# A change to a kernel

A Trainium2 kernel in raw Bass. Each change is traced through the code before it is run; then its result is given, and at the end why.

## The inputs

From the reference program:

~~~python
D_MODEL = 1024
BATCH = 1
SEQ = 1024
DEPTH = 1
DEC_BATCH = 8
DEC_SEQ = 1
PAST_LEN = 1024
PAGE_SIZE = 128
MIX_WIDTH = D_MODEL
HEAD_DIM = 64
CONV_A_WIDTH = MIX_WIDTH // 4
CONV_A_KERNEL = 31
H_DELTA = (3 * MIX_WIDTH) // (8 * HEAD_DIM)
H_FOX = (3 * MIX_WIDTH) // (8 * HEAD_DIM)
DELTA_WIDTH = H_DELTA * HEAD_DIM
FOX_WIDTH = H_FOX * HEAD_DIM
SHORT_CONV = 4
DELTA_CHUNK = 64
Q_BLOCK = 128
FORGET_BIAS_INIT = 2.0
D_FF = ((-(-8 * D_MODEL // 3) + 255) // 256) * 256
SPLITS = [
    CONV_A_WIDTH,
    2 * CONV_A_WIDTH,
    2 * CONV_A_WIDTH + 3 * DELTA_WIDTH,
    2 * CONV_A_WIDTH + 4 * DELTA_WIDTH,
    2 * CONV_A_WIDTH + 4 * DELTA_WIDTH + H_DELTA,
    2 * CONV_A_WIDTH + 4 * DELTA_WIDTH + 2 * H_DELTA,
    2 * CONV_A_WIDTH + 4 * DELTA_WIDTH + 2 * H_DELTA + 3 * FOX_WIDTH,
]
N_IN = SPLITS[-1] + H_FOX
kernel_name = 'hymba_conformer_gdn_fox_step'
~~~

The reference program's inputs, by name, type and shape:

~~~text
x_prompt: float32 [1, 1024, 1024]
x_sample: float32 [8, 1, 1024]
cache_k: float32 [1, 80, 128, 6, 64]
cache_v: float32 [1, 80, 128, 6, 64]
cache_logf: float32 [1, 80, 128, 6]
page_table: int32 [8, 8]
state_conv_a: float32 [1, 8, 30, 256]
state_conv_b: float32 [1, 8, 3, 1152]
state_delta: float32 [1, 8, 6, 64, 64]
w_in: float32 [1, 1024, 3218]
conv_a_w: float32 [1, 31, 256]
conv_a_b: float32 [1, 256]
ln_a_g: float32 [1, 256]
ln_a_b: float32 [1, 256]
conv_b_w: float32 [1, 4, 1152]
a_log: float32 [1, 6]
dt_bias: float32 [1, 6]
norm_b_g: float32 [1, 64]
f_bias: float32 [1, 6]
w_out: float32 [1, 1024, 1024]
g_pre_mix: float32 [1, 1024]
g_post_mix: float32 [1, 1024]
g_pre_ffn: float32 [1, 1024]
g_post_ffn: float32 [1, 1024]
w_gate: float32 [1, 1024, 2816]
w_up: float32 [1, 1024, 2816]
w_down: float32 [1, 2816, 1024]
~~~

## The kernel

This version passes the check below. Parts that the changes do not touch are left out, as marked.

~~~python
from contextlib import ExitStack
import concourse.bass as bass
import numpy as np
from concourse import mybir
F32 = mybir.dt.float32
F32R = mybir.dt.float32r
I32 = mybir.dt.int32
ALU = mybir.AluOpType
ACT = mybir.ActivationFunctionType
AX_X = mybir.AxisListType.X
P = 128
D = 1024
SEQ = 1024
# ... lines 14 to 22 left out
PAIRS = H // 2
# ... lines 24 to 29 left out
NC = SEQ // P
# ... lines 31 to 41 left out
T_A, T_GATE, T_QB, T_KB, T_VB, T_Z, T_QC, T_KC = 0, 2, 4, 7, 10, 13, 16, 19
# ... lines 43 to 174 left out
def load_bias(eng, m, h, to, signal):
    line = m.c_dram[h * NC:(h + 1) * NC].rearrange("t p -> (t p)").unsqueeze(0)
    eng.dma_start(to[:], line.to_broadcast([P, SEQ])).then_inc(signal, 16)
class RowNorm:
# ... lines 179 to 185 left out
    def square(self, act, src, junk, c, n):
# ... lines 187 to 237 left out
def load_norm_rows(nc, m, h_hi, h_lo):
    with Phase(nc) as ctx:
# ... lines 240 to 258 left out
        ps = ctx.enter_context(nc.psum_tensor("ps_rows", [P, 4, 512], F32))
# ... lines 260 to 267 left out
        with nc.Block() as block:
# ... lines 269 to 319 left out
            def _(act):
                def square(c):
# ... lines 322 to 442 left out
def project_and_convolve(nc, m, h_hi, h_lo, begun):
    with Phase(nc) as ctx:
# ... lines 445 to 450 left out
        N = len(order)
# ... lines 452 to 575 left out
        def wait_emptied(eng, n):
            count = len([i for i in range(n + 1) if on_dve(i) == on_dve(n)])
            eng.wait_ge(emptied_dve if on_dve(n) else emptied_act, count)
# ... lines 579 to 583 left out
        with nc.Block() as block:
# ... lines 585 to 662 left out
            def _(pe):
                def fill(n):
# ... lines 665 to 708 left out
                    elif kind == "k_rows":
                        j, b0 = what
                        wait_taken(pe, KEYS[j])
                        for c in range(4):
                            last = pe.transpose(bank[:, c * P:(c + 1) * P],
                                                m.proj[:, T_KC + j, (4 * b0 + c) * P:(4 * b0 + c + 1) * P], m.ident[:])
# ... lines 715 to 759 left out
                    elif kind == "gram":
                        b, = what
                        wait_emptied(pe, number["spread", 2 * PAIRS - 1, NG - 1])
                        for i in range(PAIRS):
                            for e in range(2):
                                rows, cols = slice(e * HD, (e + 1) * HD), slice(b * HD, (b + 1) * HD)
                                into = bank[rows, i * P:(i + 1) * P].rearrange("p (k t) -> p k t", k=2)
                                last = pe.matmul(into, m.proj[rows, T_KB + i, cols],
                                                 m.proj[rows, T_QB + i:T_KB + i + 1:T_KB - T_QB, cols], start=True,
                                                 stop=True)
                    elif kind == "own_k":
                        wait_taken(pe, KEYS[2])
                        for j in range(PAIRS):
                            last = pe.transpose(bank[0:NS, j * P:(j + 1) * P], m.proj[:, T_KC + j, SEQ:T], m.ident[:])
                    elif kind == "own_q":
                        wait_taken(pe, QUERIES[2])
                        for j in range(PAIRS):
                            last = pe.transpose(bank[0:NS, j * P:(j + 1) * P], m.proj[:, T_QC + j, SEQ:T], m.ident[:])
# ... lines 778 to 783 left out
                for s in range(N):
# ... lines 785 to 788 left out
                    for k in range(KD):
# ... lines 790 to 795 left out
                        for what in slots.get((s, k), ()):
                            fill(number[what])
            @block.scalar
            def _(act):
# ... lines 800 to 804 left out
                def take(s):
                    act.wait_ge(multiplied, s + 1)
                    t = order[s]
                    to, bank = grouped(u[:, t] if t < T_GATE else m.proj[:, t]), main[s % 2][:, :, 0:TG]
# ... lines 809 to 814 left out
                def silu(j):
                    act.wait_ge(b_conv, j + 1)
                    act.activation(m.proj[:, T_QB + j], m.proj[:, T_QB + j], ACT.Silu).then_inc(silu_done, 1)
                    if j < 6:
# ... lines 819 to 823 left out
                        act.activation(sq[j % 2][:], m.proj[:, T_QB + j], ACT.Square).then_inc(squared, 1)
                def empty(*what):
                    n = number[what]
                    act.wait_ge(filled, n + 1)
                    return side[n % 2]
                def out_rows(j, b0):
                    bank = empty("k_rows", j, b0)
# ... lines 831 to 841 left out
                def conv_rows(g):
                    bank = empty("b_rows", g)
# ... lines 844 to 853 left out
                act.copy(m.fs_v_cols[:].rearrange("p m b -> p (m b)"), empty("own_v")[:, 0:PAIRS * NS]).then_inc(
                    emptied_act, 1)
                act.copy(sa[:].rearrange("p j b w -> p (j b w)"), empty("state_a")[:, 0:480]).then_inc(emptied_act, 1)
                act.copy(sb[:].rearrange("p j b w -> p (j b w)"), empty("state_b")[:, 0:216]).then_inc(emptied_act, 1)
                for s in range(1, N):
# ... lines 859 to 875 left out
                    if s == 5:
                        act.wait_ge(gates_done, 1)
                        act.copy(a_rows[:], empty("a_rows")[0:KA - 1 + NS, 0:CA]).then_inc(emptied_act, 1)
                    if s - 1 in CONV:
                        silu(s - 1 - CONV[0])
                    if s == 8:
                        act.copy(flat(m.fs_logf[:]), empty("page_bias")[:, 0:NS * NPAGE * H]).then_inc(emptied_act, 1)
# ... lines 883 to 894 left out
                    if s == 16:
                        act.activation(m.exps[:].rearrange("p k c n -> p (k c n)"), empty("cums")[:, 0:3 * NC * H],
                                       ACT.Exp).then_inc(cum_exps, 1)
                        act.mul(neg_c[:], empty("c_sum")[:, 0:NC * H].rearrange("p (t h) -> p h t", h=H), -1.0 / SCALE).then_inc(
                            emptied_act, 1)
                    if s == 17:
                        act.mul(m.fs_q_rows[:], empty("own_q")[0:NS, 0:DW], SCALE).then_inc(emptied_act, 1)
                        out_rows(0, 0)
                        out_rows(0, 1)
                        act.copy(cum_rows[:].rearrange("p k t -> p (k t)"), empty("c_rows")[0:H * NC, 0:3 * P]).then_inc(
# ... lines 905 to 911 left out
                    if s == 19:
                        act.activation(root_a[:], empty("a_sums")[0:NG * 32, 0:TG], ACT.Sqrt, scale=1.0 / CA,
# ... lines 914 to 919 left out
                    if s == 20:
                        act.wait_ge(k_stored[0], 16 * PAIRS)
                        act.copy(own_k_rows[:], empty("own_k")[0:NS, 0:DW]).then_inc(emptied_act, 1)
# ... lines 923 to 925 left out
                    if s == 21:
                        act.copy(m.fs_own_all[:], empty("own")[:, 0:NS * H]).then_inc(emptied_act, 1)
# ... lines 928 to 934 left out
            def _(dve):
# ... lines 936 to 938 left out
                done = [0]
# ... lines 940 to 947 left out
                def tap_some(count):
                    for tap, j in taps[done[0]:done[0] + count]:
                        weight = m.cols_a[:, CONV_A_W + 2 * tap + j:CONV_A_W + 2 * tap + j + 1]
                        if tap == 0:
                            dve.wait_ge(zeroed, 1)
                            dve.wait_ge(u_done, j + 1)
                            one = dve.tensor_scalar(gate[:, j, 0:SEQ], pad[:, j, 0:SEQ], weight,
                                                    m.cols_a[:, CONV_A_B + j:CONV_A_B + j + 1], ALU.mult, ALU.add)
                        else:
                            dve.wait_ge(a_conv, last_of[j])
                            one = dve.scalar_tensor_tensor(out=gate[:, j, 0:SEQ], in0=pad[:, j, tap:tap + SEQ],
                                                           scalar=weight, in1=gate[:, j, 0:SEQ], op0=ALU.mult, op1=ALU.add)
                        one.then_inc(a_conv, 1)
                        done[0] += 1
                        last_of[j] = done[0]
                def conv(s):
                    j = s - CONV[0]
                    ps, tile = main[s % 2], m.proj[:, T_QB + j]
# ... lines 966 to 971 left out
                    dve.tensor_copy(raw_b[:, j], ps[:, 2, SEQ - KB + 1 - 2 * TG:TG]).then_inc(b_raw, 1)
# ... lines 973 to 980 left out
                    last = dve.scalar_tensor_tensor(out=tile[:, SEQ:T], in0=ps[:, 2, SEQ - 2 * TG:TG], scalar=w_b(j, 3),
                                                    in1=part_b[:, j * NS:(j + 1) * NS], op0=ALU.mult, op1=ALU.add)
                    last.then_inc(b_conv, 1)
                def empty(*what):
                    n = number[what]
                    dve.wait_ge(filled, n + 1)
                    return side[n % 2]
                def sums(j):
                    bank = empty("sums", j)[0:NG * 32, 0:TG]
# ... lines 990 to 1009 left out
                def normalise(n):
                    j, g = divmod(n, NG)
                    part_of = m.proj[:, T_QB + j, group(g)]
                    dve.scalar_tensor_tensor(out=part_of, in0=part_of, scalar=SCALE if j < 3 else 1.0,
                                             in1=empty("spread", j, g)[:, 0:TG], op0=ALU.mult, op1=ALU.mult).then_inc(
# ... lines 1015 to 1021 left out
                dve.sem_inc(args, 1)
                dve.wait_ge(exps, 3)
                step(dve.tensor_scalar(ww[:], e[:], 1.0, None, ALU.add))
                dve.sem_inc(ones, 1)
# ... lines 1026 to 1036 left out
                dve.sem_inc(gates_done, 1)
# ... lines 1038 to 1044 left out
                for s in range(1, N):
# ... lines 1046 to 1049 left out
                    if s == 4:
                        widen(1)
                        for j in range(2):
# ... lines 1053 to 1055 left out
                            step(dve.scalar_tensor_tensor(out=part[:], in0=u[:, j, SEQ:T], scalar=w_a(j, KA - 1),
                                                          in1=part[:], op0=ALU.mult, op1=ALU.add))
                            dve.tensor_scalar(gate[:, j, SEQ:T], part[:], m.cols_a[:, CONV_A_B + j:CONV_A_B + j + 1],
# ... lines 1059 to 1061 left out
                    if s == 18:
                        for g in range(NG):
                            bank = empty("mean", g)
# ... lines 1065 to 1070 left out
                            dve.sem_inc(emptied_dve, 1)
                    if s == 20:
                        for g in range(NG):
                            bank = empty("a_spread", g)
# ... lines 1075 to 1078 left out
                            dve.sem_inc(emptied_dve, 1)
# ... lines 1080 to 1084 left out
                    if s == 16:
                        dve.tensor_copy(m.gb[:].rearrange("p k c b i -> p (k c b i)"), empty("gates")[:, 0:2 * NC * H]).then_inc(
# ... lines 1087 to 1117 left out
                    elif s in (16, 17):
                        tap_some(4)
                        assert s == 16 or done[0] == 2 * KA, done
                        if s == 16:
                            dve.wait_ge(cum_exps, 1)
                            dve.tensor_copy(m.cums[:].rearrange("p c n -> p (c n)"), empty("cums")[:, 0:NC * H]).then_inc(
# ... lines 1124 to 1134 left out
                    if s == 19:
                        sums_a = empty("a_sums")[0:NG * 32, 0:TG]
# ... lines 1137 to 1153 left out
                    if s == 21:
                        dve.wait_ge(first_scaled, 1)
                        dve.wait_ge(multiplied, s)
                        for n in range(2):
                            products = empty("gram", n)[:, 0:PAIRS * P].rearrange("p (i k t) -> p i k t", i=PAIRS, k=2)
# ... lines 1159 to 1164 left out
                            dve.sem_inc(emptied_dve, 1)
# ... lines 1166 to 1168 left out
def delta_rule(nc, m):
    with Phase(nc) as ctx:
# ... lines 1171 to 1190 left out
        kd = [put(f"kd{n}", tile) for n in range(2)]
        ke = put("ke", tile)
        vb = put("vb", tile)
        u = put("u", tile)
        neg_w = put("neg_w", tile)
        v_new = put("v_new", [P, PAIRS, HD])
        q_rows = put("q_rows", [P, DW])
        q_hl = put("q_hl", [P, DW], F32R)
        rows = [m.first_rows, m.d_second_rows]
        ps = ctx.enter_context(nc.psum_tensor("dl_ps", [P, 8, 512], F32))
        heads = lambda b: ps[:, b, 0:W].rearrange("p (n t) -> p n t", n=2 * PAIRS)
        stage = (4, 5)
        update, out = 6, 7
        half = lambda e: slice(e * HD, (e + 1) * HD)
        LEVELS = 5
        PIECES = ((0, 3), (3, 6), (6, 8))
        pair_up = [(n, e) for n in range(2 * PAIRS) for e in range(2)]
        names = ("state_zero", "keep_ready", "qd_ready", "diff_added", "gram_done", "rows_done", "uw_done", "ws_done", "s_done",
                 "o_done", "q_spread", "q_exp_done", "decay_done", "u_copied", "w_copied", "o_copied", "q_copied",
                 "beta_decayed", "lt_done", "qk_done", "ke_done", "kd_done", "vb_done", "v_new_done", "s_added", "keys_used",
                 "first_masked", "tt_init", "q_zeroed", "q_high", "q_low")
        (state_zero, keep_ready, qd_ready, diff_added, gram_done, rows_done, uw_done, ws_done, s_done,
# ... lines 1213 to 1215 left out
        bias_masked, first_scored, first_maxed, first_exps, logf_added = semaphores(
            nc, ctx, *["dl_" + n for n in ("bias_masked", "first_scored", "first_maxed", "first_exps", "logf_added")])
        first_scores = lambda e: ps[:, 2 * e:2 * e + 2].rearrange("p b n -> p (b n)")
# ... lines 1219 to 1229 left out
        with nc.Block() as block:
# ... lines 1231 to 1252 left out
            def _(act):
# ... lines 1254 to 1284 left out
                act.sem_inc(decay_done, 1)
                act.sem_inc(q_exp_done, 1)
                act.wait_ge(q_zeroed, 1)
                act.copy(q_hl[0:NS], m.fs_q_rows[:]).then_inc(q_high, 1)
                for new, lo, hi, done in rounds():
# ... lines 1290 to 1302 left out
                    if done == NC - 1:
                        for e in range(2):
                            act.wait_ge(first_maxed, e + 1)
                            act.activation(m.first_x[e][:], m.first_x[e][:], ACT.Exp, bias=m.neg_max[:, 0, e:e + 1], scale=-1.0,
                                           accum_out=m.total[:, 0, e:e + 1]).then_inc(first_exps, 1)
                    if done is not None:
                        copy_out(done)
# ... lines 1310 to 1316 left out
            def _(pool):
# ... lines 1318 to 1335 left out
                def multiply_keys(b, p):
# ... lines 1337 to 1339 left out
                    keys = m.fs_keys[:, g0:g1]
                    pool.tensor_tensor(keys, keys, q_rows[:].unsqueeze(1).broadcast_to([P, g1 - g0, DW]),
# ... lines 1342 to 1347 left out
                def decay_queries(c):
                    pool.wait_ge(q_exp_done, c + 1)
                    q = m.proj[:, T_QB:T_QB + PAIRS, c * P:(c + 1) * P].rearrange("p i (b t) -> p b i t", b=2)
# ... lines 1351 to 1353 left out
                pool.sem_inc(keep_ready, 1)
                pool.sem_inc(diff_added, 1)
                pool.sem_inc(beta_decayed, 1)
                pool.sem_inc(first_masked, 1)
                pool.sem_inc(tt_init, 1)
                pool.sem_inc(qd_ready, 1)
                pool.memset(m.state[:], 0.0).then_inc(state_zero, 1)
                keep(1)
                for new, lo, hi, done in rounds():
# ... lines 1363 to 1379 left out
                for e in range(2):
                    diag = m.first_bias[e][:, SEQ - P:SEQ]
# ... lines 1382 to 1387 left out
            def _(dve):
# ... lines 1389 to 1391 left out
                dve.sem_inc(qk_done, 1)
                dve.sem_inc(lt_done, 1)
                dve.sem_inc(t_turned[0], 1)
# ... lines 1395 to 1411 left out
                def score(b, p):
                    g0, g1 = PIECES[p]
                    keys = m.fs_keys[:, g0:g1]
                    dve.wait_ge(keys_used, 3 * b + p + 1)
                    dve.tensor_reduce(m.fs_s[:, b, g0:g1].rearrange("p g h -> p (g h)"),
                                      keys.rearrange("p g (h d) -> p (g h) d", h=H), AX_X, ALU.add).then_inc(scored[p], 1)
# ... lines 1418 to 1425 left out
                def new_state(c, b):
                    n = 2 * c + b
                    dve.wait_ge(s_done, n + 1)
# ... lines 1429 to 1463 left out
                def decay_keys(c):
                    dve.wait_ge(rows_done, c + 1)
                    if c >= 2:
                        dve.wait_ge(s_done, 2 * (c - 2) + 2)
                    dve.tensor_tensor(kd[c % 2][:], heads(stage[0]), over_t(m.exps[:, 1, c]), ALU.mult).then_inc(
                        kd_done, 1)
                for new, lo, hi, done in rounds():
                    if done is not None:
                        new_values(done, 0)
# ... lines 1473 to 1476 left out
                    if done is not None:
                        new_state(done, 0)
# ... lines 1479 to 1485 left out
                    if done is not None:
                        new_values(done, 1)
# ... lines 1488 to 1504 left out
                    if done is not None:
                        new_state(done, 1)
                    if done == NC - 2:
                        for e in range(2):
                            dve.wait_ge(first_scored, e + 1)
                            dve.wait_ge(bias_masked, e + 1)
                            dve.tensor_tensor_reduce(m.first_x[e][:], first_scores(e), m.first_bias[e][:], -SCALE, 3e38,
                                                     ALU.add, ALU.min, m.neg_max[:, 0, e:e + 1]).then_inc(first_maxed, 1)
# ... lines 1513 to 1516 left out
            def _(pe):
# ... lines 1518 to 1546 left out
                def gram(c):
# ... lines 1548 to 1553 left out
                    for n, e in pair_up:
                        i = n % PAIRS
                        into = ps[half(e), stage[n // PAIRS], i * P:(i + 1) * P].rearrange("p (k t) -> p k t", k=2)
                        last = pe.matmul(into, m.proj[half(e), T_KB + i, tokens(c, n)],
                                         m.proj[half(e), T_QB + i:T_KB + i + 1:T_KB - T_QB, tokens(c, n)], start=True,
                                         stop=True)
                    last.then_inc(gram_done, 1)
                def turn_rows(c):
# ... lines 1562 to 1566 left out
                    for bank, t in zip(stage, (T_KB, T_VB)):
                        for n, e in pair_up:
                            last = pe.matmul(heads(bank)[half(e), n], m.proj[half(e), t + n % PAIRS, tokens(c, n)],
# ... lines 1570 to 1601 left out
                def from_values(c, b):
# ... lines 1603 to 1605 left out
                            last = pe.matmul(ps[half(e), update, i * HD:(i + 1) * HD], kd[c % 2][half(e), b * PAIRS + i],
                                             v_new[half(e), i], start=True, stop=True)
                    last.then_inc(s_done, 1)
                    for i in range(PAIRS):
                        for e in range(2):
                            last = pe.matmul(heads(out)[half(e), b * PAIRS + i], v_new[half(e), i],
# ... lines 1612 to 1617 stand in the diff
                        lower_times_t(lo, 1)
                        spread_query(lo)
                    elif lo is not None:
                        spread_query(lo)
                        lower_times_t(lo, 1)
                    if hi is not None:
# ... lines 1624 to 1635 stand in the diff
                        lower_times_t(lo, 2)
                    if hi is not None:
                        lower_times_t(hi, 5)
                    if done is not None:
                        from_state(done, 1)
                    if lo is not None:
# ... lines 1642 to 1647 left out
                    if done is not None:
                        from_values(done, 1)
                    if lo is not None:
                        next_t(lo, 3)
                    if hi == NC - 1:
                        pe.wait_ge(t_added[hi % 2], of_level(hi, LEVELS))
                        for b in range(0, SEQ, 512):
                            for e in range(2):
                                last = pe.matmul(first_scores(e)[:, b:b + 512], m.proj[half(e), T_QC, SEQ - P:SEQ],
                                                 m.proj[half(e), T_KC, b:b + 512], start=True, stop=True)
                                if b + 512 == SEQ:
# ... lines 1659 to 1661 left out
def attend(nc, m):
    with Phase(nc) as ctx:
        at = nc.alloc_sbuf_tensor_at
        off = O_H + KD * T * 4
        N = NS * H
# ... lines 1667 to 1679 left out
        second_bias = [put(f"bias1_{e}", [P, SEQ]) for e in range(2)]
        x = [[put(f"x{s}_{e}", [P, SEQ]) for e in range(2)] for s in range(2)]
        units = [(j, i) for j in range(PAIRS) for i in reversed(range(NC))]
        U = len(units)
        x[0] = m.first_x
        neg_max, total = m.neg_max, m.total
        off += 2 * U * 8
# ... lines 1687 to 1689 left out
        third_bias = [put(f"bias2_{e}", [P, SEQ]) for e in range(2)]
# ... lines 1691 to 1695 left out
        ab = put("ab", [NS, 2 * H])
        ab_all = put("ab_all", [P, NS, 2, PAIRS])
        keys = put("keys", [P, 2, NS, PAIRS])
        qkv = put("qkv", [P, 3 * PAIRS, NS])
        assert off <= O_TAIL_KV, off
        off = O_TAIL_KV + 2 * SEQ * 4
        peak = put("peak", [P, N])
# ... lines 1703 to 1719 left out
        sq = at("at_sq", [P, PAIRS, SEQ], F32, offset=O_PROJ + 2 * KV_BYTES)
        pt = [at(f"at_pt{s}", [P, 2 * NC, P], F32, offset=O_PROJ + 3 * KV_BYTES + s * 2 * NC * P * 4) for s in range(2)]
        assert 3 * KV_BYTES + 4 * NC * P * 4 <= T_Z * T * 4
        ps = m.ps
# ... lines 1724 to 1726 left out
        half = lambda e: slice(e * HD, (e + 1) * HD)
# ... lines 1728 to 1730 left out
        (s_done, masked, maxed, exp_done, filled, emptied_dve, emptied_act, pv_done, y_done, p_padded, sample_mixed,
         qkv_copied, inv_done) = semaphores(
             nc, ctx, *["at_" + n for n in (
                 "s_done", "masked", "maxed", "exp_done", "filled", "emptied_dve", "emptied_act", "pv_done", "y_done",
                 "p_padded", "sample_mixed", "qkv_copied", "inv_done")])
        (states_in, ab_ready, keys_ready, logf_added, peaked, diag_done, shifted, p_done, den_summed, dx_used, decayed,
         stored, squared, small_ready, rooted, inverted, hl_zeroed, hi_done, chain, topped, den_chain, gated) = semaphores(
             nc, ctx, *["as_" + n for n in (
                 "states_in", "ab_ready", "keys_ready", "logf_added", "peaked", "diag_done", "shifted", "p_done",
                 "den_summed", "dx_used", "decayed", "stored", "squared", "small_ready", "rooted", "inverted", "hl_zeroed",
                 "hi_done", "chain", "topped", "den_chain", "gated")])
        values_in = semaphores(nc, ctx, *[f"as_values_in{s}" for s in range(2)])
        out_in = semaphores(nc, ctx, *[f"at_out_in{k}" for k in out_late])
# ... lines 1744 to 1752 stand in the diff
        plan[4] = [("dx", 0), ("recip", 0, 1)]
        plan[5] = [("den",), ("dx", 1), ("tot", 0, 1)]
        plan[6] = [("dx", 2), ("fin", 0, 1)]
        plan[7] = [("dx", 3)]
        plan[8] = [("o", 0), ("o", 1), ("recip", 0, 0), ("values", 0, 1)]
        plan[9] = [("tot", 0, 0), ("sums", 3)]
        plan[10] = [("fin", 0, 0), ("root",)]
        plan[11] = [("inverse",), ("values", 0, 2)]
        plan[12] = [("inv", 0), ("recip", 1, 1), ("rows", 0)]
        plan[13] = [("norm", 0, 0), ("norm", 1, 0), ("tot", 1, 1), ("values", 1, 0)]
        plan[14] = [("norm", 2, 0), ("fin", 1, 1), ("inv", 1)]
        plan[15] = [("values", 1, 1)]
        plan[16] = [("recip", 1, 0)]
        plan[17] = [("norm", 0, 1), ("tot", 1, 0)]
        plan[18] = [("norm", 1, 1), ("fin", 1, 0)]
        plan[19] = [("norm", 2, 1), ("inv", 2), ("recip", 2, 1)]
        plan[20] = [("norm_last",), ("tot", 2, 1), ("values", 1, 2)]
        plan[21] = [("fin", 2, 1), ("rows", 1)]
        plan[22] = [("recip", 2, 0), ("mix",)]
        plan[23] = [("tot", 2, 0)]
        closing = [("fin", 2, 0)]
        NO_BANK = ("square", "den_sum", "recip", "root", "inverse", "mix")
        on_act = lambda what: what[0] in ("v", "ab", "o", "rows") or what[0] == "values" and what[2] == 0
        HL = ("tot", "inv")
        items, by_act, of_step, turns = [], [], [], []
        def add(what, act):
# ... lines 1779 to 1786 stand in the diff
            side = [w for w in plan[u] if w[0] not in NO_BANK]
            turns.append([])
            of_step.append([])
            late = [w for w in side if w[0] == "values"]
            side = [w for w in side if w[0] != "values"]
            for k in range(max(len(parts), len(side))):
# ... lines 1793 to 1796 left out
                if k < len(side):
                    of_step[u].append(add(side[k], on_act(side[k])))
            for what in late:
                of_step[u].append(add(what, on_act(what)))
        last_items = [add(what, on_act(what)) for what in closing]
# ... lines 1802 to 1806 left out
        def wait_emptied(eng, what):
            n = place[what]
            eng.wait_ge(emptied_act if by_act[n] else emptied_dve, sum(a == by_act[n] for a in by_act[:n + 1]))
        with nc.Block() as block:
            @block.sync
            def _(sp):
# ... lines 1813 to 1845 left out
                sp.wait_ge(s_done, 4 * NC)
# ... lines 1847 to 1851 left out
            def _(pool):
# ... lines 1853 to 1861 left out
                def beside(what):
                    if what[0] == "dx":
# ... lines 1864 to 1866 left out
                        pool.tensor_tensor(pair, pair, ab_all[:, 2 * k:2 * k + 2, 0].unsqueeze(3).broadcast_to(
# ... lines 1868 to 1870 left out
                    elif what[0] == "norm":
                        i, g = what[1:]
                        wait_emptied(pool, what)
                        part = m.yT[:, 2 + i, wide(g)]
                        pool.tensor_tensor(part, part, m.proj[:, T_Z + i, wide(g)], ALU.mult).then_inc(gated, 1)
                    elif what[0] == "norm_last":
                        wait_emptied(pool, what)
                        part = m.yT[:, 2:2 + PAIRS, SEQ:T]
# ... lines 1879 to 1896 stand in the diff
            def _(pe):
                def scores(u):
                    j, i = units[u]
                    if u >= 1:
                        pe.wait_ge(maxed, 2 * u)
                    n = (i + 1) * P
                    for b in range(0, n, 512):
                        w = min(512, n - b)
                        for e in range(2):
                            mm = pe.matmul(scores_of(e)[:, b:b + w], m.proj[half(e), T_QC + j, i * P:(i + 1) * P],
                                           m.proj[half(e), T_KC + j, b:b + w], start=True, stop=True)
                            if b + w == n:
                                mm.then_inc(s_done, 1)
                def fill(n):
# ... lines 1911 to 1922 left out
                    elif kind == "v":
                        pe.wait_ge(qkv_copied, 1)
                        for i in range(PAIRS):
                            last = pe.transpose(bank[0:NS, i * P:(i + 1) * P], qkv[:, 2 * PAIRS + i], m.ident[:])
                    elif kind == "ab":
                        pe.wait_ge(ab_ready, 2)
                        for b in range(NS):
                            last = pe.matmul(bank[:, b * 2 * H:(b + 1) * 2 * H], m.ident[0:NS, b:b + 1].to_broadcast([NS, P]),
                                             ab[:], start=True, stop=True)
                    elif kind == "peak":
                        pe.wait_ge(peaked, 1)
                        last = pe.transpose(bank[0:N, 0:P], peak[:], m.ident[:])
# ... lines 1935 to 1937 left out
                    elif kind == "dx":
                        k = what[1]
                        if k == 0:
                            wait_emptied(pe, ("v",))
                            pe.wait_ge(keys_ready, 2)
                            pe.wait_ge(states_in, 96)
                        for c in range(2):
# ... lines 1945 to 1950 left out
                            for i in range(PAIRS):
                                for e in range(2):
                                    last = pe.matmul(into[half(e), i], keys[half(e), 0, b, i:i + 1].to_broadcast([HD, HD]),
# ... lines 1954 to 1957 left out
                    elif kind == "o":
                        pe.wait_ge(dx_used, 4)
                        for b in range(NS // 2):
                            for i in range(PAIRS):
                                for e in range(2):
                                    at_b = NS // 2 * what[1] + b
                                    last = pe.matmul(bank[half(e), i * NS // 2 + b:i * NS // 2 + b + 1], state[half(e), at_b, i],
                                                     qkv[half(e), i, at_b:at_b + 1], start=True, stop=True)
# ... lines 1966 to 2028 left out
                def sample_out(blocks):
                    for k in blocks:
                        if k in (2, 3, 4):
                            pe.wait_ge(gated, 2 * PAIRS + 1)
                        elif k >= 5:
                            pe.wait_ge(sample_mixed, 6)
                        pe.wait_ge(out_landed[k], 16)
                        for g in range(4):
                            last = pe.matmul(ps[g * 32:g * 32 + NS, 3, 0:QUARTER], m.yT[:, k, SEQ:T],
# ... lines 2038 to 2048 stand in the diff
                    if u >= 1:
                        values(u - 1)
                    if U - 4 <= u < U - 1:
                        sample_out(((1, 0), (2, 4), (3,))[u - U + 4])
                values(U - 1)
                for n in last_items:
                    fill(n)
# ... lines 2056 to 2065 left out
            def _(act):
# ... lines 2067 to 2071 left out
                def empty(n):
                    what, bank = items[n], bank_of(n)
                    kind = what[0]
                    if kind == "turn":
                        turned(act, act.copy, n).then_inc(emptied_act, 1)
                        return
                    wait_filled(act, what)
                    if kind == "v":
                        last = act.mul(v_rows[:], bank[0:NS, 0:DW], -1.0)
                    elif kind == "ab":
                        for e in range(2):
                            last = act.copy(ab_all[half(e)], bank[half(e), 0:NS * 2 * H].rearrange(
                                "p (b k i e) -> p e b k i", b=NS, k=2, e=2)[:, e])
                    elif kind == "o":
                        cols = slice(SEQ + NS // 2 * what[1], SEQ + NS // 2 * (what[1] + 1))
                        last = act.copy(m.yT[:, 2:2 + PAIRS, cols], bank[:, 0:PAIRS * NS // 2].rearrange(
                            "p (m b) -> p m b", m=PAIRS))
                    elif kind == "values":
                        s = what[1]
                        if s > 0:
                            wait_filled(act, ("rows", s - 1))
                        last = act.copy(rows[:], bank[:, 0:DW])
                    else:
                        s = what[1]
                        for i in range(PAIRS):
                            taken = bank[:, i * P:(i + 1) * P].rearrange("p (c h) -> p c h", h=32)
                            last = act.copy(m.fs_out[:, i, QUAD * s:QUAD * (s + 1)], taken[:, :, 2 * i:2 * i + 2])
                    last.then_inc(emptied_act, 1)
# ... lines 2100 to 2108 left out
                def beside(what):
# ... lines 2110 to 2113 left out
                    elif what[0] == "square":
                        act.wait_ge(qkv_copied, 1)
                        act.activation(sq[:, what[1]], m.yT[:, 2 + what[1], 0:SEQ], ACT.Square).then_inc(squared, 1)
                    elif what == ("o", 1):
                        wait_emptied(act, what)
                        act.wait_ge(p_done, 2)
                        act.activation(sq_last[:], m.yT[:, 2:2 + PAIRS, last_chunk], ACT.Square).then_inc(squared, 1)
                    elif what[0] == "root":
                        act.wait_ge(small_ready, PAIRS + 1)
                        act.activation(small[:, 1], small[:, 0], ACT.Sqrt).then_inc(rooted, 1)
                act.copy(qkv[:], m.proj[:, T_QB:T_QB + 3 * PAIRS, SEQ:T]).then_inc(qkv_copied, 1)
# ... lines 2125 to 2132 stand in the diff
                    for k in range(3):
                        for n in ahead[k]:
                            if items[n][0] in HL:
                                cut_high(items[n])
                            else:
                                empty(n)
                        if k < 2 and u + 1 < U:
                            exponents(u + 1, k)
                    for what in plan[u]:
                        beside(what)
                    if u == U - 4:
# ... lines 2144 to 2146 left out
                    if u == U - 3:
# ... lines 2148 to 2151 left out
            def _(dve):
                step = Chain(dve, chain)
                den_step = Chain(dve, den_chain)
                def shift(u, e):
                    j, i = units[u]
                    dve.wait_ge(s_done, 2 * u + e + 1)
# ... lines 2158 to 2167 left out
                def mix_samples():
# ... lines 2169 to 2172 left out
                    for e in range(2):
# ... lines 2174 to 2177 left out
                        mixed(dve.tensor_tensor(m.yT[half(e), 5:8, SEQ:T], taken[half(e), :, :, e], of_heads(m.fs_den),
                                                ALU.mult))
                def empty(n):
# ... lines 2181 to 2186 left out
                    if kind == "peak":
# ... lines 2188 to 2190 left out
                    elif kind == "top":
# ... lines 2192 to 2195 left out
                        dve.sem_inc(emptied_dve, 1)
                    elif kind == "dx":
# ... lines 2198 to 2200 left out
                        dve.wait_ge(keys_ready, 2)
                        dve.tensor_tensor(dx[k % 2][:], bank[:, 0:DW].rearrange("p (b i d) -> p b i d", b=2, i=PAIRS),
                                          keys[:, 1, 2 * k:2 * k + 2].unsqueeze(3).broadcast_to([P, 2, PAIRS, HD]),
# ... lines 2204 to 2211 left out
                    elif kind == "sums":
# ... lines 2213 to 2220 left out
                        dve.sem_inc(emptied_dve, 1)
# ... lines 2222 to 2240 left out
                    else:
                        part = m.yT[:, 2:2 + PAIRS, SEQ:T]
# ... lines 2243 to 2260 left out
                dve.sem_inc(maxed, 2)
                dve.wait_ge(logf_added, 1)
                den_step(dve.tensor_reduce(peak[:].rearrange("p (b h) -> p b h", b=NS),
                                           m.fs_s[:].rearrange("p b g h -> p b h g"), AX_X, ALU.max))
                dve.tensor_tensor(peak[:], peak[:], m.fs_own_all[:], ALU.max).then_inc(peaked, 1)
                for u in range(U):
                    mine = [n for n in of_step[u] if not by_act[n]]
                    ahead = [], mine[:1], mine[1:]
                    for k in range(3):
                        for n in ahead[k]:
                            empty(n)
                        if k < 2 and u + 1 < U:
                            shift(u + 1, k)
                    for what in plan[u]:
# ... lines 2275 to 2277 left out
                    if u == U - 3:
# ... lines 2279 to 2283 left out
                    if u == U - 2:
# ... lines 2285 to 2287 left out
                finish(U - 1)
                for n in last_items:
                    empty(n)
def mix_and_feed(nc, m):
    with Phase(nc) as ctx:
# ... lines 2293 to 2380 left out
        ps = m.ps
# ... lines 2382 to 2410 left out
        WIDE = 6 * pairs
# ... lines 2412 to 2478 left out
        with nc.Block() as block:
            @block.sync
            def _(sp):
# ... lines 2482 to 2527 left out
                for p in range(1, tiles):
# ... lines 2529 to 2534 left out
                    if p == 2:
                        sp.wait_ge(s_x1_done, 1)
                        sp.dma_start(m.x1_dram[SEQ:T], sample_x[:]).then_inc(s_x1_stored, 16)
# ... lines 2538 to 2585 left out
            def _(pool):
# ... lines 2587 to 2633 left out
                for u in range(NF):
# ... lines 2635 to 2637 left out
                    if u % 2 == 1:
                        i = u // 2
                        for n, (done, f, a) in enumerate(((c22_done, 1, 1), (c21_done, 1, 0), (c12_done, 0, 1))):
                            pool.wait_ge(done, u + 1)
# ... lines 2642 to 2652 left out
            def _(act):
# ... lines 2654 to 2686 left out
                def gate_rest(u, n):
                    done, f, a = ((c22_done, 1, 1), (c21_done, 1, 0), (c12_done, 0, 1))[n]
                    act.wait_ge(done, u + 1)
# ... lines 2690 to 2714 left out
                def square(t):
# ... lines 2716 to 2826 left out
            def _(dve):
# ... lines 2828 to 2991 left out
                for p in range(1, tiles):
# ... lines 2993 to 3005 left out
                    if p == 4:
                        dve.wait_ge(s_turned, 1)
                        dve.tensor_tensor(h2[:, :, SEQ:T], columns(slice(6, 8))[:, :, 0:NS],
# ... lines 3009 to 3113 left out
            def _(pe):
# ... lines 3115 to 3242 left out
                def pass_step(j):
                    k, q, width = j % pairs, (j - WIDE) % 8, width_of(j)
                    pe.wait_ge(step_lo, parts(j))
                    pe.wait_ge(last_lo_cut, k + 1)
                    for n in range(KH):
                        if k == 0:
                            wait_out(j, n)
                        for r, (w, h) in enumerate(((last_hi, p_hi), (last_hi, p_lo), (last_lo, p_hi))):
                            last = pe.matmul(ps[:, n, 0:width], w[k][:, n * P:(n + 1) * P], h[q][:, 0:width],
# ... lines 3252 to 3297 left out
def program(nc, m):
# ... lines 3299 to 3307 left out
    m.first_bias = [at(f"first_bias{e}", [P, SEQ], F32, offset=O_TAIL_KV + e * SEQ * 4) for e in range(2)]
    m.first_bias_in = nc.alloc_semaphore("first_bias_in")
    m.first_x = [at(f"first_x{e}", [P, SEQ], F32, offset=O_H + COLS + (2 + e) * SEQ * 4) for e in range(2)]
    m.neg_max = at("neg_max", [P, PAIRS * NC, 2], F32, offset=O_H + COLS + 6 * SEQ * 4)
    m.total = at("total", [P, PAIRS * NC, 2], F32, offset=O_H + COLS + 6 * SEQ * 4 + PAIRS * NC * 8)
    constants(nc, m)
    m.vtok = at("vtok", [P, NC + 1, NV], F32, offset=O_VTOK)
    first_delta_tensors(nc, m)
    fox_sample_tensors(nc, m)
    output_weights(nc, m)
    h_hi = at("h_hi", [P, KD, T], F32R, offset=O_H)
    h_lo = at("h_lo", [P, KD, T], F32R, offset=O_H + COLS)
    begun = load_norm_rows(nc, m, h_hi, h_lo)
    m.proj = at("proj", [P, NPROJ, T], F32, offset=O_PROJ)
    m.yT = at("yT", [P, KD, T], F32, offset=O_H)
    project_and_convolve(nc, m, h_hi, h_lo, begun)
    delta_rule(nc, m)
    with ExitStack() as both:
        m.ps = both.enter_context(nc.psum_tensor("am_ps", [P, 8, 512], F32))
        attend(nc, m)
        mix_and_feed(nc, m)
def tables():
    i = np.arange(P)
    row, col = i[:, None], i[None, :]
    t = np.zeros((14, P, P), np.float32)
    t[0] = row == col
    t[1] = row <= col
    t[2] = row > col
# ... lines 3336 to 3371 left out
_OUTS = [(1, SEQ, D), (NS, 1, D), (1, 1, SEQ, H, HD), (1, 1, SEQ, H, HD), (1, 1, SEQ, H), (1, 1, KA - 1, CA),
# ... lines 3373 to 3395 left out
~~~

## The check

Each version is built for the chip and then run in the instruction-level simulator with its race detector on. The run must end, and the outputs must be finite and agree with the reference within bounds. A version can fail by a data race, a semaphore race, a deadlock, NaN or inf, wrong values, a read of memory that it has not written, or a refusal by the build. The simulator fills memory that was never written with NaN and refuses most reads of bytes that still belong to an earlier tile.

## Change 1, to the kernel above

~~~diff
--- before.py
+++ after.py
@@ -1612,6 +1612,11 @@
                                              qk[c % 4][half(e), b * PAIRS + i], start=False, stop=True,
                                              skip_group_check=True)
                     last.then_inc(o_done, 1)
+                def second_scores(b, width):
+                    pe.wait_ge(first_maxed, 2)
+                    for e in range(2):
+                        pe.matmul(first_scores(e)[:, b:b + width], m.proj[half(e), T_QC, SEQ - 2 * P:SEQ - P],
+                                  m.proj[half(e), T_KC, b:b + width], start=True, stop=True)
                 pe.sem_inc(gram_done, 1)
                 for new, lo, hi, done in rounds():
                     if lo == 0:
@@ -1624,12 +1629,16 @@
                         lower_times_t(hi, 4)
                     if done is not None:
                         from_state(done, 0)
+                    if done == NC - 1:
+                        second_scores(0, 512)
                     if lo is not None:
                         next_t(lo, 1)
                     if hi is not None:
                         next_t(hi, 4)
                     if done is not None:
                         from_values(done, 0)
+                    if done == NC - 1:
+                        second_scores(512, SEQ - P - 512)
                     if new is not None:
                         gram(new)
                     if lo is not None:
@@ -1744,9 +1753,8 @@
         out_landed = {**{k: m.o_in[k] for k in m.o_early}, **dict(zip(out_late, out_in))}
         out_done, first_y_hi = semaphores(nc, ctx, "at_out_done", "at_first_y_hi")
         bias_in = [m.first_bias_in] + semaphores(nc, ctx, "at_bias_in1", "at_bias_in2")
-        opening = [("v",), ("ab",)]
         plan = {u: [] for u in range(U)}
-        plan[0] = [("square", 0), ("peak",)]
+        plan[0] = [("v",), ("ab",), ("square", 0), ("peak",)]
         plan[1] = [("square", 1), ("top",), ("sums", 0)]
         plan[2] = [("square", 2), ("sums", 1)]
         plan[3] = [("sums", 2), ("den_sum",), ("values", 0, 0)]
@@ -1779,8 +1787,6 @@
             items.append(what)
             by_act.append(act)
             return len(items) - 1
-        for what in opening:
-            add(what, on_act(what))
         for u, (j, i) in enumerate(units):
             blocks = 2 * (i + 1)
             parts = [("turn", u, b0, min(b0 + 4, blocks)) for b0 in range(0, blocks, 4)]
@@ -1879,18 +1885,19 @@
                         pool.tensor_tensor(part, part, m.proj[:, T_Z:T_Z + PAIRS, SEQ:T], ALU.mult).then_inc(gated, 1)
                 pool.sem_inc(masked, 2)
                 pool.sem_inc(logf_added, 1)
-                wait_emptied(pool, ("ab",))
-                k_cols = qkv[:, PAIRS:2 * PAIRS].rearrange("p m b -> p b m")
-                for c in range(2):
-                    pool.tensor_tensor(keys[:, c], k_cols, ab_all[:, :, c], ALU.mult).then_inc(keys_ready, 1)
                 masks(1)
                 pool.memset(m.fs_p_wide[:, NS * NPAGE * H:], 0.0).then_inc(p_padded, 1)
                 pool.wait_ge(logf_added, 1)
                 for s in range(2):
                     pool.memset(hl[s][:].bitcast(F32), 0.0).then_inc(hl_zeroed, 1)
+                k_cols = qkv[:, PAIRS:2 * PAIRS].rearrange("p m b -> p b m")
                 for u in range(U):
                     if u + 2 < U:
                         masks(u + 2)
+                    if u == 0:
+                        wait_emptied(pool, ("ab",))
+                        for c in range(2):
+                            pool.tensor_tensor(keys[:, c], k_cols, ab_all[:, :, c], ALU.mult).then_inc(keys_ready, 1)
                     for what in plan[u]:
                         beside(what)
             @block.tensor
@@ -2038,11 +2045,9 @@
                                              out_raw[k][:, g * QUARTER:(g + 1) * QUARTER], start=(k == OUT_ORDER[0]),
                                              stop=(k == OUT_ORDER[-1]), skip_group_check=True)
                         last.then_inc(out_done, 1)
-                pe.sem_inc(s_done, 2)
-                for n in range(len(opening)):
-                    fill(n)
+                pe.sem_inc(s_done, 4)
                 for u in range(U):
-                    if u + 1 < U:
+                    if 2 <= u + 1 < U:
                         scores(u + 1)
                     for n in of_step[u]:
                         fill(n)
@@ -2125,8 +2130,6 @@
                 act.mul(ab[:, H:2 * H], m.gates[0:NS, NC, 2 * H:3 * H], -1.0).then_inc(ab_ready, 1)
                 act.activation(ab[:, 0:H], m.gates[0:NS, NC, H:2 * H], ACT.Exp).then_inc(ab_ready, 1)
                 act.sem_inc(exp_done, 2)
-                empty(0)
-                empty(1)
                 for u in range(U):
                     mine = [n for n in of_step[u] if by_act[n] or items[n][0] in HL]
                     ahead = mine[:1], mine[1:2], mine[2:]
~~~

### Trace

1. The hunks in order.
- H1: new `second_scores(b, width)` in `delta_rule`, PE block. It waits `first_maxed >= 2` and writes `first_scores(e)[:, b:b + width]` in `dl_ps` banks 0 to 3. No `then_inc`.
- H2: two calls in the round `done == NC - 1`, with (0, 512) and (512, 384).
- H3: `opening` removed, `("v",)` and `("ab",)` go to the front of `plan[0]`.
- H4: the loop that added `opening` to `items` is removed, so item numbers shift.
- H5: the Pool products into `keys` move into the trip `u == 0`, after `masks(2)`. Semaphores `emptied_act`, `keys_ready`.
- H6: PE in `attend` raises `s_done` by 4 instead of 2, drops the opening fills and skips `scores(1)`.
- H7: ScalarE drops `empty(0)` and `empty(1)`.

2. H1, the values. `units` lists `(j, i)` with `i` reversed and NC = 8, so unit 1 is (0, 6). The skipped `scores(1)` has `n = 7 * 128 = 896`, queries in columns 768:896 of tile `T_QC`, and key blocks (0, 512) and (512, 384). `second_scores` takes queries `SEQ - 2 * P:SEQ - P` = 768:896 and widths 512 and `SEQ - P - 512` = 384. The operands agree with the skipped call.

3. H1, legality. `first_scores(e)` flattens banks `2e, 2e + 1` into 1024 columns. Columns 0:512 fill bank `2e`, and 512:896 lie inside bank `2e + 1`. Each output stays within one bank, with the operand form of the existing `hi == NC - 1` matmuls. Row tile e = 0 writes banks 0 and 1, row tile e = 1 writes banks 2 and 3, so the two row tiles share no bank.

4. H2, write after read. Can the new matmuls overwrite the first scores before VectorE has read them? The reader is `dve.tensor_tensor_reduce(m.first_x[e][:], first_scores(e), ...).then_inc(first_maxed, 1)`, once per e. `pe.wait_ge(first_maxed, 2)` needs both completions and closes the question. `stage = (4, 5)`, `update, out = 6, 7` keep the last round's printed work off banks 0 to 3. The banks of `lower_times_t` and `next_t` are in lines left out.

5. H2, a cycle? VectorE raises `first_maxed` in the round `done == NC - 2` = 6, after waiting `first_scored` and `bias_masked`. PE raises `first_scored` under `hi == NC - 1`. The body of `rounds()` is left out. The passing code has VectorE wait for that signal in round 6 before its round 7 work, which PE's round 7 needs through `new_values`, so the first-score matmuls come before PE's round 7 values. `bias_masked` comes from Pool after its loop of rounds, and the same VectorE wait already depended on it. PE's added wait stands after `from_state(7, 0)` and asks only for what VectorE finishes before `new_values(7, 0)`. No new cycle appears.

6. H2, completion. The four matmuls carry no increment. The Trainium skill, "TensorE: Matmul & The Clock Gate", states that matmuls start and end in program order. `from_values(7, 0)` follows the first pair and `from_values(7, 1)` follows the second, each ending in `last.then_inc(s_done, 1)` and `last.then_inc(o_done, 1)`. `new_state(7, 1)` waits for the delta-rule `s_done >= 16`, so VectorE is ordered after all four writes before it leaves the phase.

7. H6, the counts. `at_s_done` starts at 4. `shift(1, e)` waits `2 * 1 + e + 1` = 3 and 4, met at once. At u = 0, `2 <= 1` is false and no scores are issued. At u = 1, `scores(2)` waits `maxed >= 4`, then raises the count to 5 and 6, which `shift(2, e)` expects. At u = 22, `scores(23)` ends at 4 + 2 × 22 = 48, equal to the old 2 + 2 × 23. `sp.wait_ge(s_done, 4 * NC)` = 32 is still reached after unit 15. The jump from 0 to 4 is one increment and both early waits see it.

8. H6, who writes the bytes that `shift(1, e)` reads, and under which name? Before the change, `scores(1)` wrote `scores_of(e)[:, 0:896]` by PE matmuls in `attend`, where `ps = m.ps`. `program` creates that tensor after `delta_rule(nc, m)` returns: `m.ps = both.enter_context(nc.psum_tensor("am_ps", [P, 8, 512], F32))`. The new writer uses `ps = ctx.enter_context(nc.psum_tensor("dl_ps", [P, 8, 512], F32))`, which belongs to the `Phase` of `delta_rule` and is released at its end. Both shapes are 8 × 512 × 4 = 16 KiB per partition, all of PSUM, so the addresses coincide and the numbers physically survive. The name does not survive. The results that the passing code prints as crossing this boundary for unit 0 (`m.first_x`, `m.neg_max`, `m.total`) are SBUF tensors allocated in `program`, one name in both phases. Unit 1's scores cross only through PSUM.

9. Is anything written to those banks under `am_ps` first? The definition of `scores_of`, the definition of `bank_of` and the body of `shift` after its wait are left out. The printed lines show `scores(u)` as the only writer of `scores_of(e)`, and `scores(2)` waits `maxed >= 4`, which is `dve.sem_inc(maxed, 2)` plus the two shifts of unit 1. At u = 0, k = 0, `ahead[0]` is empty for VectorE and `shift(1, 0)` runs first. A fill of step 0 into the score banks would have destroyed scores in the passing version, so the fills go elsewhere. The read of the score banks through `am_ps` therefore meets bytes last written as `dl_ps`. The simulator refuses most reads of bytes that still belong to an earlier tile.

10. H3, H4 and H7. Unit 0 has `blocks = 16`, giving four `turn` parts. `side` is v, ab, peak, since `square` is in `NO_BANK`. All three are added within `range(max(4, 3))`. ScalarE empties v and ab through `mine`, as `on_act` is true for both. `fill` for v waits `qkv_copied >= 1` and for ab waits `ab_ready >= 2`, both raised by ScalarE before its loop. `wait_emptied` derives its counts from `by_act`, so the renumbering carries through.

11. H5, a cycle? Pool now runs `masks(1)`, the memsets and `masks(2)` before `wait_emptied(pool, ("ab",))`. The body of `masks` is left out. ScalarE reaches ab after `exponents(1, 0)` or `exponents(1, 1)`, which need `shift(1, k)` and at most `masks(1)`, already issued. The consumers wait `keys_ready >= 2` at `("dx", 0)` in step 4, well after u = 0. `qkv` is ordered before the products because ScalarE's ab copy depends on a PE fill placed after the v fill, which waited `qkv_copied`. Nothing printed blocks here.

12. Weighing. The counts, operands and bank guards of the new matmuls hold. The fault of steps 8 and 9 does not depend on the schedule: the first VectorE shift in `attend` reads PSUM that no instruction has written under `am_ps`. A race report at the phase boundary ranks lower, since step 6 orders VectorE after the writes. The forecast is a refused read of an earlier tile's bytes at `shift(1, 0)`.

Verdict before the run: it reads memory that it has not written, or goes out of bounds (chance of passing: 17 in 100).

### Result

The version read memory that it had not written, or went out of bounds.

~~~text
RuntimeError: Attempt to read data for psum tensor am_ps (id: 9) accessed memory that's potentially conflicting with
  - dl_ps (line 1200, 
~~~

## Trying a fix

Steps 8 and 9 found this fault. In the message, `am_ps` (id 9) is the tensor being read and line 1200 is where `dl_ps` is created; the text is cut after that. One tensor must span both phases.

~~~diff
--- before.py
+++ after.py
@@ -1198,5 +1198,5 @@
         q_hl = put("q_hl", [P, DW], F32R)
         rows = [m.first_rows, m.d_second_rows]
-        ps = ctx.enter_context(nc.psum_tensor("dl_ps", [P, 8, 512], F32))
+        ps = m.ps
         heads = lambda b: ps[:, b, 0:W].rearrange("p (n t) -> p n t", n=2 * PAIRS)
         stage = (4, 5)
@@ -3325,7 +3325,7 @@
     m.yT = at("yT", [P, KD, T], F32, offset=O_H)
     project_and_convolve(nc, m, h_hi, h_lo, begun)
-    delta_rule(nc, m)
     with ExitStack() as both:
         m.ps = both.enter_context(nc.psum_tensor("am_ps", [P, 8, 512], F32))
+        delta_rule(nc, m)
         attend(nc, m)
         mix_and_feed(nc, m)
~~~

The scores of unit 1 are now written and read under `am_ps`, which stays allocated from `delta_rule` through `mix_and_feed`. PSUM use stays at 16 KiB per partition, since `dl_ps` goes. Operands and counts are unchanged. The remaining risks are left-out lines: the banks of the last round, `bank_of` after the renumbering, the body of `masks`, and a race at the phase boundary. A pass is likely. Chance of passing: 82 in 100.

The patched version passed the check.

The run confirms that one PSUM tensor across both phases closes the refused read, and that the whole change then passes; it was not run on a chip. The patch gives the scores one tensor lifetime, adds no wait and gives up no part of the change. Both tensors cover all of PSUM, so the addresses and the printed instructions stay as they were: the patch only quiets the check, and on a chip the program likely does the same with or without it. The tensor now has to stay allocated through `delta_rule`. No other printed handover needs mending. The two edits were tested only together, and the run does not say which instruction made the refused read.

## Why change 1 failed

The rule that decides the case is the simulator's, given with the check: most reads under one tensor of bytes that still belong to an earlier one are refused, even where the addresses coincide. Before the change, `scores(1)` in `attend` wrote the banks under the reader's own tensor first.

The Trainium skill, "PSUM — Partial Sum Buffer", states that PSUM data persists, so with the ordering unchanged by the repair likely only the checker objects (not run on a chip).

The trace in hindsight. Steps 8 and 9 decided it, and they hold. Step 9 is loose where it looks at `scores(u)` alone: `sample_out` writes bank 3 as well, but only from u = U - 4 on, which does not touch the read at u = 0. Step 9 rested on left-out lines (`scores_of`, `bank_of`, the body of `shift`), and the message confirms the two names but not the instruction. Steps 4, 5 and 11 rested on the left-out `rounds()`, `lower_times_t`, `next_t` and `masks`. The patched version keeps those lines and passes, so in the simulator there is no cycle, no race at the phase boundary and no fill that spoils the scores. Its outputs also bear out that `scores_of` uses the same banks as `first_scores`.

To carry over. When work is hoisted into an earlier phase and its on-chip result is read in a later one, check that both phases use the same allocated tensor, here one `psum_tensor`. The simulator refuses most reads under one name of bytes last written under another, even at equal addresses.
